# A change to a kernel

A Trainium2 kernel in Tile. Each change is traced through the code before it is run; then its result is given, and at the end why.

## The inputs

From the reference program:

~~~python
D_MODEL = 1024
BATCH = 1
SEQ = 256
DEPTH = 1
GRID_W = 64
CTX_LEN = 256
HEAD_DIM = 64
ROPE_THETA = 10000.0
NORM_EPS = 1e-6
F32 = jnp.float32
A_HEADS = 4
A_QK = HEAD_DIM
A_V = 2 * HEAD_DIM
A_QBLOCK = 128
B_HEADS = 4
B_DK = HEAD_DIM // 2
B_DV = HEAD_DIM
B_GATE_RANK = 16
B_GATE_TAU = 16.0
B_CHUNK = 64
C_HEADS = 4
C_DH = HEAD_DIM
NA_ROWS = 8
NA_COLS = 16
A_WIDTH = A_HEADS * A_V
B_WIDTH = B_HEADS * B_DV
C_WIDTH = C_HEADS * C_DH
MIX_WIDTH = A_WIDTH + B_WIDTH + C_WIDTH
IN_SIZES = (A_HEADS * 2 * A_QK, A_HEADS * 2 * A_QK, A_WIDTH,
            B_HEADS * B_DK, B_HEADS * B_DK, B_WIDTH, B_WIDTH, 2 * B_GATE_RANK,
            C_WIDTH, C_WIDTH, C_WIDTH)
IN_WIDTH = sum(IN_SIZES)
N_GROUPS = 4
EXPERTS_PER_GROUP = 8
N_EXPERTS = N_GROUPS * EXPERTS_PER_GROUP
TOP_K = 2
EXPERT_HIDDEN = 512
MOE_BLOCK = 128
DEPTH_2 = 2
CHUNK = 64
Q_BLOCK = 128
EPS = 1e-6
A_HEADS_2 = 8
A_NOPE = 64
A_ROPE = 32
A_VDIM = 64
A_QLORA = 256
A_KVLORA = 128
B_DIM = 64
POOL_CH = 64
def setup_inputs(seed=0):
    out = dict(first_inputs(seed))
    for name, value in second_inputs(seed + 1).items():
        if name != "x":
            out[name + "_2"] = value
    return out
def setup_inputs(seed=0):
    import zlib
    import numpy as np
    out = dict(_drawn_inputs(seed))
    spreads = {}
    factors = {'diff_sub_g': 3.909,
     'gla_b_decay': 3.305,
     'gla_norm_g': 5.83,
     'na_rel_bias': 50.343,
     'b_router_group': 7.248,
     'b_router_expert': 3.128,
     'q_norm_g_2': 3.09,
     'kv_norm_g_2': 3.105,
     'b_group_2': 8.0,
     'b_expert_2': 2.843,
     'final_g_2': 21.352,
     'pool_scale_2': 3.116}
    for name, (base, spread) in spreads.items():
        noise = np.random.default_rng([zlib.crc32(name.encode()), seed]).standard_normal(out[name].shape)
        drawn = base * np.exp(spread * noise) if base else spread * noise
        out[name] = jnp.asarray(drawn.astype(out[name].dtype))
    for name, factor in factors.items():
        out[name] = (out[name] * factor).astype(out[name].dtype)
    return out
~~~

## The kernel

This version passes the check below. Parts that the changes do not touch are left out, as marked.

~~~python
import math
from contextlib import ExitStack
import numpy as np
import concourse.bass as bass
import concourse.tile as tile
from concourse import mybir
from concourse._compat import with_exitstack
F32 = mybir.dt.float32
F32R = mybir.dt.float32r
I32 = mybir.dt.int32
AF = mybir.ActivationFunctionType
OP = mybir.AluOpType
# ... lines 13 to 23 left out
SEQ_A = "A k0 B s0 s1 C k1 t0 D i0 E t1 F i1 t2 G p0 H t3 p1"
# ... lines 25 to 30 left out
class Block:
    def __init__(self, kind, first, n, at=0, spare=False):
        self.kind, self.first, self.n, self.at, self.spare = kind, first, n, at, spare
        self.width = 128 // n
def _plan(start, statics, wide, early, wides, pairs, late):
    lead = statics // wide
# ... lines 37 to 39 left out
    blocks = [Block("static", start + wide * i, wide) for i in range(lead)] + quads[:early]
    for r, halves in enumerate(wides):
        blocks += [Block("rank", r, 1, 128 * i) for i in range(halves)]
    blocks += [Block("rank", len(wides) + 2 * i, 2) for i in range(pairs)] + quads[early:]
    main = len(blocks)
    blocks += [Block("rank", len(cap) + 2 * i, 2, spare=True) for i in range(SPARE // 2)]
    return start, statics, lead, blocks, main, len(cap), cap
PLAN = {1: _plan(8, 4, 2, 3, (2, 1), 2, 2), 2: _plan(8, 8, 4, 0, (), 4, 4)}
# ... lines 48 to 56 left out
def _consts_main():
    i_ = np.arange(128)
    ident = np.eye(128)
# ... lines 60 to 70 left out
    for k in (1, 2):
        st0, ns, lead, _, _, nr, cap = PLAN[k]
# ... lines 73 to 75 left out
        pad[:32, 24 + k] = 128 // (ns // lead) * static
        pad[:32, 72 + 32 * k:72 + 32 * k + nr] = np.array(cap)[None, :]
    return np.concatenate([ident, strict, iota1, rev8, pad], 1).astype(np.float32)
CM = {"ident": (0, 128), "strict": (128, 256), "iota1": (256, 512), "rev8": (512, 520), "key1": (520, 521),
# ... lines 80 to 82 left out
N_CM = 712
# ... lines 84 to 94 left out
    same = (u // 64) == (s // 64)
# ... lines 96 to 123 left out
    st = np.concatenate([s0, s1], 1)
# ... lines 125 to 135 left out
C2 = {"cos": (0, 256), "sin": (256, 512), "mla": (512, 896), "st": (896, 1280), "neg": (1280, 1664),
      "tri": (1664, 1792), "band": (1792, 1792 + 4 * 384)}
VEC = {}
def _vec_slots():
# ... lines 140 to 146 stand in the diff
N_VEC = _vec_slots()
def layout(inputs):
    g = {k: np.asarray(v) for k, v in inputs.items()}
    a = {}
    a["x"] = g["x"].reshape(256, 1024)
    a["ctx"] = g["ctx"].reshape(2, 128, 1024).transpose(1, 0, 2).reshape(128, 2048)
    wm = g["w_mod"][0]
    a["wmod"] = wm[:, 2048:].reshape(8, 128, 2, 2048).transpose(2, 0, 1, 3)
    a["wmod0"] = wm[:, :2048].reshape(8, 128, 2, 8, 128).transpose(3, 1, 0, 2, 4)
    bg = np.zeros((128, 2, 512), np.float32)
    bm = g["b_mod"][0].reshape(3, 4, 512)[1:]
    for i in range(4):
        bg[32 * i:32 * i + 2] = bm[None, :, i]
    a["bg"] = bg.reshape(128, 1024)
# ... lines 161 to 166 left out
    a["win"] = np.stack([w[:, order[n]].reshape(8, 128, 256).transpose(1, 0, 2) for n in WIN_BLOCKS])
# ... lines 168 to 170 left out
    a["wgb"] = wg.reshape(8, 128, 64).transpose(1, 0, 2)
# ... lines 172 to 174 left out
        wd[32 * d + 16] = g["gla_b_decay"][0, d]
    a["wdec"] = wd
    a["wout"] = g["w_out"][0].reshape(2, 4, 128, 2, 512).transpose(3, 0, 2, 1, 4).reshape(4, 128, 4, 512)
    a["up1"] = g["w_expert_up"][0].reshape(32, 4, 2, 128, 1024).transpose(0, 1, 3, 2, 4)
# ... lines 179 to 185 stand in the diff
        wr.append(np.concatenate([g["w_group_2"][l], g["w_expert_2"][l]], 1))
        br.append(np.concatenate([g["b_group_2"][l], g["b_expert_2"][l]]))
    wr = [r.reshape(8, 128, 36).transpose(1, 0, 2).reshape(128, 288) for r in wr]
    a["wr1"] = wr[0]
    win2, wuq2, wsm2 = [], [], []
    for l in range(2):
        w = g["w_in_2"][l]
        kr = np.tile(np.arange(384, 416), 4)
        blocks = [np.arange(0, 256), np.concatenate([np.arange(256, 384), kr])]
        blocks += [np.arange(416 + 256 * i, 416 + 256 * (i + 1)) for i in range(4)]
        win2.append(np.stack([w[:, b].reshape(8, 128, 256).transpose(1, 0, 2) for b in blocks]))
        uq = g["w_uq_2"][l].reshape(256, 8, 96)
        nope = uq[:, :, :64].reshape(256, 512)
# ... lines 199 to 201 left out
        wuq2.append(np.concatenate([nope, rope.reshape(256, 256)], 1).reshape(2, 128, 768).transpose(1, 0, 2))
        ukv = g["w_ukv_2"][l].reshape(128, 8, 128)
# ... lines 204 to 206 left out
        pw = pw.reshape(2, 128, 128).transpose(1, 0, 2).reshape(128, 256)
        wsm2.append(np.concatenate([ukv[:, :, :64].reshape(128, 512), ukv[:, :, 64:].reshape(128, 512), pw,
                                    wr[1 + l]], 1))
    a["win2"], a["wuq2"], a["wsm2"] = np.stack(win2), np.stack(wuq2), np.stack(wsm2)
    a["wout2"] = g["w_out_2"].reshape(2, 2, 4, 128, 2, 512).transpose(0, 4, 1, 3, 2, 5).reshape(2, 4, 128, 4, 512)
    v = np.zeros((128, N_VEC), np.float32)
    def put(name, arr):
        o0, o1 = VEC[name]
        v[:arr.shape[0], o0:o1] = arr
    def col(vec):
        return vec.reshape(-1, 128).T
# ... lines 218 to 223 stand in the diff
    put("ggla", np.tile(g["gla_norm_g"][0], 2)[:, None])
    one = np.zeros((128, 1), np.float32)
    one[16] = one[48] = 1.0
    put("one", one)
    a["br"] = np.stack(br).reshape(1, 108)
    for l in range(2):
        put(f"n1g{l}", col(g["norm1_g_2"][l]))
        put(f"n2g{l}", col(g["norm2_g_2"][l]))
        put(f"qg{l}", col(g["q_norm_g_2"][l]))
        put(f"kvg{l}", col(g["kv_norm_g_2"][l]))
# ... lines 234 to 240 stand in the diff
    dc = np.clip(c[None, :] - c[:, None], -15, 15) + 15
    st = np.clip(c - 8, 0, 48)
    ok = (c[None, :] >= st[:, None]) & (c[None, :] < st[:, None] + 16)
    idx = np.where(ok, dr * 31 + dc, 15 * 31)
    rp = np.concatenate([g["na_rel_bias"][0].reshape(4, 15 * 31), np.full((4, 1), NEG, np.float32)], 1)
    a["bias"] = rp[:, idx].reshape(4, 2, 128, 256).transpose(2, 0, 1, 3)
    a["cm"], a["c1"], a["c2"] = _consts_main(), _consts_first(), _consts_second()
# ... lines 248 to 250 left out
class Stream:
    def __init__(self, nc, pool, slots, queue=None):
        self.nc, self.pool, self.free = nc, pool, list(slots)
        self.queue = queue or nc.sync
        self.specs, self.ready = [], []
        self.want, self.held = 0, []
        self.kinds = {}
    def unit(self, slot, dt=F32):
        u = Unit()
        u.slot = slot
        if self.kinds.get(slot, (None,))[0] != dt:
# ... lines 262 to 264 left out
    def add(self, src, dst=None):
        self.specs.append((src, dst))
    def pump(self):
        while self.specs:
            src, dst = self.specs[0]
            if dst is not None:
                self.queue.dma_start(dst, src)
                self.specs.pop(0)
                continue
            if not self.free:
                return
            if callable(src):
# ... lines 277 to 288 stand in the diff
    def reserve(self, n):
        self.want += n
    def borrow(self, dt=F32):
        return self.unit(self.held.pop(0), dt)
    def release(self, *units):
        for u in units:
            if self.want:
                self.want -= 1
                self.held.append(u.slot)
            else:
                self.free.append(u.slot)
        self.pump()
class K:
    pass
def _flat1(ap):
    n = len(ap.shape)
    ap = ap.rearrange("e p a b -> (e p) a b") if n == 4 else ap.rearrange("e p a -> (e p) a")
    return _flat(ap)
def _flat(ap):
    n = len(ap.shape)
# ... lines 309 to 313 left out
def hybrid_kernel(ctx: ExitStack, tc: tile.TileContext, A, out, dbg=None):
    nc = tc.nc
    pe, act, dve, pool = nc.tensor, nc.scalar, nc.vector, nc.gpsimd
    cons = ctx.enter_context(tc.tile_pool(name="cons", bufs=1))
    ringp = ctx.enter_context(tc.tile_pool(name="ringp", bufs=1))
    ctx.enter_context(tc.manual_schedule())
    def dump(name, ap):
        if dbg is not None and name in dbg:
            nc.gpsimd.dma_start(dbg[name], ap)
    def mark(label):
        if dbg is not None and "_mark" in dbg:
            dbg["_mark"](label)
    S = Stream(nc, ringp, range(RING - LENT - 1))
    lent = [S.unit(RING - LENT + i, F32R if i < 8 else F32) for i in range(LENT)]
    X = Unit()
    def take_x(u):
        X.u, X.t = u, u.t.rearrange("p (a d) -> p a d", a=2)
    take_x(S.unit(RING - LENT - 1))
    vecs = cons.tile([128, N_VEC], F32, name="vecs")
    cm = cons.tile([128, N_CM], F32, name="cm")
    S.add(A["vecs"], vecs)
    S.add(A["x"].rearrange("(a p) d -> p a d", p=128), X.t)
    S.add(A["cm"], cm)
    S.add(A["ctx"])
    S.add(_flat(A["wmod0"][0]))
    def stream_first(wgb, small):
        S.add(_flat(A["win"][0]))
        S.add(_flat(A["wgb"]), wgb)
        for u in range(1, 8):
            S.add(_flat(A["wmod0"][u]))
        for src, dst in small:
            S.add(src, dst)
        S.add(A["c1"])
        for b in range(1, 12):
            S.add(_flat(A["win"][b]))
            if 2 <= b < 10:
                S.add(A["wmod"][0, b - 2])
            if b == 9:
                S.add(A["bg"])
        S.add(_flat(A["bias"]))
        for u in range(8):
            S.add(A["wmod"][1, u])
        for u in range(4):
            S.add(_flat(A["wout"][u]))
    routes = {}
    def expert(R, u):
# ... lines 360 to 365 stand in the diff
        rank = blk.first + i
        def get():
            if key not in routes:
                return None
            R = routes[key]
            ap = _flat1(src[bass.ds(expert(R, rank), 1)][(slice(None),) + sub])
            if rank < 2:
                return ap
            if "n" not in R.regs:
                nr = PLAN[key[0]][5]
                R.regs["n"] = nc.values_load(R.info[0:1, nr + SPARE + 1:nr + SPARE + 2], engines=[ENG.SP], min_val=0,
                                             max_val=32)
            return ap, R.regs["n"] > rank
        return get
    def add_moe(key, ups, dns, nu, nd):
        _, _, lead, blocks, NL, _, _ = PLAN[key[0]]
# ... lines 382 to 400 stand in the diff
                if b == 0:
                    S.add(A["c2"][:, 0:1792])
                if b == 1:
                    S.add(_flat(A["wuq2"][l]))
                    S.add(A["wsm2"][l])
            S.add(A["c2"][:, 1792:])
# ... lines 407 to 413 stand in the diff
        return cm[:, CM[n][0]:CM[n][1]]
    ident = cmc("ident")
    ones = cons.tile([128, 128], F32, name="ones")
    dve.memset(ones, 1.0)
# ... lines 418 to 432 left out
    def inv_root(wk, v, n, tag, tiles=None):
# ... lines 434 to 451 left out
    def transpose_cols(ps, src, dst, scale, bias, off):
        for dp in range(4):
            pt = bank(ps)
            for i in range(2):
                for a in range(2):
                    pe.transpose(pt[:, i * 256 + a * 128:i * 256 + (a + 1) * 128],
                                 src[:, a, (2 * dp + i) * 128:(2 * dp + i + 1) * 128], ident)
            for i in range(2):
# ... lines 460 to 462 left out
                if i == 0:
                    if bias is None:
                        act.activation(o, s, AF.Copy, scale=scale[:, dt:dt + 1])
                    else:
                        act.activation(o, s, AF.Identity, scale=scale[:, dt:dt + 1], bias=bias[:, dt:dt + 1])
                elif bias is None:
                    dve.tensor_scalar(o, s, scale[:, dt:dt + 1], None, op0=OP.mult)
                else:
                    dve.tensor_scalar(o, s, scale[:, dt:dt + 1], bias[:, dt:dt + 1], op0=OP.mult, op1=OP.add)
# ... lines 472 to 478 left out
    def blk(t, a, hf):
        return t[:, a, hf * 512:(hf + 1) * 512]
    def inv_rms(wk, ss, n, shape, tag):
        r = wk.tile(shape, F32, name="rs" + tag)
        act.activation(r, ss, AF.Ln, scale=1.0 / n, bias=epst)
# ... lines 484 to 495 left out
    def out_begin(ps, mixT, order):
        O = K()
        O.mixT, O.order, O.n = mixT, order, 0
        O.us = [S.take() for _ in range(4)]
# ... lines 500 to 510 left out
    def out_route(kind, O, E, finish, wr, brow, xT, tmp, spent):
        ss = cons.tile([128, 6], F32, name="ss")
        def finished(po, a, sl, j):
            finish(a, sl, po)
            act.activation(po, X.t[:, a, sl], AF.Square, scale=1.0 / 32, accum_out=ss[:, j:j + 1])
# ... lines 516 to 520 left out
        R.nh = 2 if kind == 1 else 1
        ps = R.es.enter_context(tc.tile_pool(name="psM" + E.name, bufs=1, space=PSUM))
        R.hu, R.lu = S.borrow(F32R), S.borrow(F32R)
# ... lines 524 to 529 left out
        R.mm = lambda: tag("mm", bufs=4 - R.nh)
        R.up = lambda: tag("up", R.nh * 512)
        R.y = [None] * 4
        def start_y(j):
            R.y[j] = bank(E.ps, "po" if j < 2 else "tr")
            pe.matmul(R.y[j], lhsT=ident, rhs=X.t[:, j // 2, j % 2 * 512:j % 2 * 512 + 512], start=True, stop=False,
                      skip_group_check=True)
        def group(a, c0, n, j):
            po = R.mm()[:, 0:n]
# ... lines 539 to 541 left out
        def trans(a, k0, n, on_act):
            pt = bank(E.ps, "tr")
            for j in range(n):
                k = k0 + j
                pe.transpose(pt[:, j * 128:(j + 1) * 128], X.t[:, a, k * 128:(k + 1) * 128], ident)
# ... lines 547 to 572 left out
        def choose(a):
# ... lines 574 to 581 left out
            rev8 = cmc("rev8").rearrange("p (g e) -> p g e", g=1).to_broadcast(s8)
            rev4 = cmc("rev8")[:, 0:4]
            dve.reduce_max(gm, lg, axis=AX.X)
            dve.reduce_max(m1, le, axis=AX.X)
            dve.scalar_tensor_tensor(ogf, lg, gm, rev4, op0=OP.is_equal, op1=OP.mult)
            dve.tensor_tensor(o1, le, m1.to_broadcast(s8), op=OP.is_equal)
            dve.reduce_max(gb, ogf, axis=AX.X)
            dve.tensor_mul(o1, o1, rev8)
            dve.tensor_scalar(ogf, ogf, gb, None, op0=OP.is_equal)
            dve.reduce_max(mb, o1, axis=AX.X)
            dve.tensor_mul(rg, rev8, og.to_broadcast(s8))
            dve.tensor_tensor(o1, o1, mb.to_broadcast(s8), op=OP.is_equal)
# ... lines 594 to 668 left out
    def first_phase():
        with ExitStack() as es:
            wk = es.enter_context(tc.tile_pool(name="wkA", bufs=1))
# ... lines 672 to 679 left out
            lam = spareq[:, 256:384].rearrange("p (a b) -> p a b", a=2)
# ... lines 681 to 694 left out
            blocks = []
# ... lines 696 to 725 left out
            xn = b1.t.rearrange("p (a d) -> p a d", a=2)
# ... lines 727 to 765 left out
            def h_piece(dt):
                hf = wh.tile([128, 512], F32, name="hf", bufs=2)
                for i in range(2):
                    sl = slice(i * 256, (i + 1) * 256)
                    act.activation(hf[:, sl], xrs[dt // 4][:, dt % 4, sl], AF.Identity, scale=G1[:, dt, i:i + 1],
                                   bias=modT[:, 0, dt, i:i + 1])
# ... lines 772 to 987 left out
            st, kj, at = [None, None], {}, {}
# ... lines 989 to 1080 left out
            bias = Unit()
# ... lines 1082 to 1257 left out
    def moe_phase(kind, l, R, final=None):
        _, _, lead, blocks, NL, NR, _ = PLAN[kind]
        NS = NR + SPARE
        hid = 512 if kind == 1 else 256
        nf = hid // 128
        uw = 2 * hid
        nh = uw // 512
        key = (kind, l)
        with ExitStack() as es:
            wx = es.enter_context(tc.tile_pool(name=f"wkX{kind}{l}", bufs=1))
            wk = es.enter_context(tc.tile_pool(name=f"wkM{kind}{l}", bufs=1))
            es.callback(R.es.close)
            mm, y = R.mm, R.y
            mark("route")
            scale = G2 if kind == 1 else vec(f"n2g{l}")
            bias = None
            if kind == 1:
                bias = wx.tile([128, 8], F32, name="bias2")
# ... lines 1276 to 1286 left out
            def sel_p(g):
                P = wk.tile([128, 2, 256], F32R, name="P")
                i = 2 * g
                while i < min(2 * g + 2, len(blocks)):
                    blk, m = blocks[i], 1
                    if i == 2 * g and i + 1 < len(blocks) and blk.at == 0:
                        nxt = blocks[i + 1]
                        if (nxt.kind, nxt.n, nxt.at, nxt.first) == (blk.kind, blk.n, 0, blk.first + blk.n):
                            m = 2
                    n, w, c = m * blk.n, blk.width, (i - 2 * g) * 128
                    sh = [128, n, w]
                    io = iota[:, blk.at:blk.at + w].rearrange("p (o r) -> p o r", o=1).to_broadcast(sh)
                    tab = rpm if blk.kind == "static" else R.rp
                    for a in range(2):
                        src = tab[:, a, blk.first:blk.first + n]
                        dve.tensor_tensor(P[:, a, c:c + n * w].rearrange("p (e r) -> p e r", e=n), io,
                                          src.rearrange("p (e o) -> p e o", o=1).to_broadcast(sh), op=OP.is_equal)
# ... lines 1304 to 1306 left out
            def sel_g(g):
                P = grp[g][0].bitcast(F32)
                p = mm()
                pair = blocks[2 * g:2 * g + 2]
                for b, blk in enumerate(pair):
                    tab, w = (R.Gf if blk.kind == "static" else R.G), blk.width
                    for e in range(blk.n):
                        o = p[w * e:w * e + w, 2 * b:2 * b + 2]
                        c = 128 * b + w * e
                        for a in range(2):
                            pe.matmul(o, lhsT=P[:, a, c:c + w], rhs=tab[:, a, blk.first + e], start=(a == 0),
                                      stop=(a == 1))
                nb = len(pair)
# ... lines 1320 to 1322 left out
            def gather(g, dp):
                P, _, xg = grp[g]
                p = mm()
# ... lines 1326 to 1334 left out
                for i in range(2):
                    dt = 2 * dp + i
                    o = p[:, i * 256:(i + 1) * 256]
                    s, b = scale[:, dt:dt + 1], (bias[:, dt:dt + 1] if kind == 1 else 0.0)
                    if i == 0:
                        act.activation(xg[:, dt], o, AF.Identity if kind == 1 else AF.Copy, scale=s, bias=b)
                    elif kind == 1:
# ... lines 1342 to 1356 left out
            dve.tensor_scalar(key1, cn, 32.0, cmc(f"key{kind}")[0:32], op0=OP.mult, op1=OP.subtract)
            dve.tensor_scalar(kd, ident[0:32, 0:32], key1, None, op0=OP.mult)
            def rank_experts():
                p = mm()
# ... lines 1361 to 1365 left out
                dve.reduce_sum(rank, cmp, axis=AX.X)
                dve.tensor_scalar(ind[:, 0:NR], cmc("dyn")[0:32, 0:NR], rank, None, op0=OP.is_equal)
                dve.tensor_mul(caps, ind[:, 0:NR], cmc(f"cap{kind}")[0:32, 0:NR])
                dve.reduce_sum(capv, caps, axis=AX.X)
                dve.tensor_add(capv, capv, cmc(f"off{kind}")[0:32])
                dve.tensor_scalar(th, cmc(f"thr{kind}")[0:32], capv, cn, op0=OP.add, op1=OP.is_lt)
                dve.reduce_sum(nu[:, 0:1], th, axis=AX.X)
                dve.tensor_scalar(nu[:, 1:2], key1, 0.5, None, op0=OP.is_gt)
            def place_units():
                pu = mm()
                pe.matmul(pu[0:32, 0:1], lhsT=strict[0:32, 0:32], rhs=nu[:, 0:1], start=True, stop=True)
                pe.matmul(pu[0:1, 4:6], lhsT=ones[0:32, 0:1], rhs=nu, start=True, stop=True)
                for a in range(2):
                    pe.transpose(pu[0:32, 128 + a * 128:256 + a * 128], rpm[:, a], ident)
# ... lines 1380 to 1383 left out
                R.rT = wk.tile([32, 256], F32, name="yh")
# ... lines 1385 to 1393 left out
            def gates():
                dg = wx.tile(s4, F32, name="dg")
                dve.tensor_sub(dg, lg, gm.to_broadcast(s4))
# ... lines 1397 to 1401 left out
                dve.reduce_sum(pg.rearrange("p a x o -> p a (x o)"), dg.rearrange("p a g o -> p a (g o)"), axis=AX.X)
                w1 = wx.tile(s4, F32, name="w1")
                dve.tensor_scalar(w1, e2, 1.0, None, op0=OP.add)
                dve.tensor_mul(w1, w1, pg.to_broadcast(s4))
# ... lines 1406 to 1408 left out
                dve.tensor_mul(o1, o1, w1.to_broadcast(s8))
                dve.tensor_mul(o2, o2, e2.to_broadcast(s8))
# ... lines 1411 to 1415 left out
                dve.tensor_copy(R.Gf[:, :, :, 0], cmc("tok").rearrange("p (a o) -> p a o", o=1).to_broadcast([128, 2, 32]))
            def publish():
                pq = mm()
# ... lines 1419 to 1421 left out
                routes[key] = R
                S.pump()
            def tables():
                pq = mm()
                for a in range(2):
# ... lines 1427 to 1430 left out
                    pe.transpose(pq[0:32, 256 + a * 128:384 + a * 128], R.Gd[:, a], ident)
# ... lines 1432 to 1435 left out
            def unit_gates():
                pw = mm()
# ... lines 1438 to 1442 left out
                dve.tensor_copy(R.G[:, :, :, 0], cmc("tok").rearrange("p (a o) -> p a o", o=1).to_broadcast([128, 2, NS]))
            st = {}
            per = 2 if kind == 1 else 4
            def shared(p):
                return p < len(blocks) and blocks[p].at > 0
            class Ring:
# ... lines 1449 to 1451 left out
                def units(self, p, tag, n):
                    if shared(p):
                        return self.kept.pop(tag)
                    if (p, tag) == (lead - 1, "down") and self.S is S:
                        return self.kept.pop("ahead")
                    us = [self.S.take() for _ in range(n)]
                    if (p, tag) == (lead - 2, "down") and self.S is S:
                        self.kept["ahead"] = [self.S.take() for _ in range(n)]
# ... lines 1460 to 1462 left out
                def done(self, p, us):
                    if not shared(p + 1):
                        self.S.release(*us)
                def up(self, p, dt, hf):
                    if dt % per == 0 and hf == 0:
                        self.us = self.units(p, ("up", dt), blocks[p].n)
                    return [u.t.rearrange("p (k c) -> p k c", k=per)[:, dt % per, hf * 512:(hf + 1) * 512]
                            for u in self.us]
                def up_done(self, p, dt):
                    if dt % per == per - 1:
                        self.done(p, self.us)
                def down(self, p, f, hf):
# ... lines 1475 to 1480 stand in the diff
                    self.done(p, self.ds)
            def reload(p, slots):
                sub = Stream(nc, ringp, slots, pool)
                sub.kinds = S.kinds
                first = blocks[p].first
                es = [nc.values_load(R.info[0:1, u:u + 1], engines=[ENG.Pool], min_val=0, max_val=31)
                      for u in (first, first + 1)]
                ups, dns = (A["up1"], A["dn1"]) if kind == 1 else (A["gu2"][l], A["dn2"][l])
                for src, n in ((ups, 8 // per), (dns, nf // 2)):
                    for i in range(n):
                        for e in es:
                            sub.add(_flat1(src[bass.ds(e, 1)][:, i]))
                sub.pump()
                return Ring(sub)
            def pair_mm(out, x_of, ws, start, stop):
                w = 128 // len(ws)
                for e, wt in enumerate(ws):
                    pe.matmul(out[w * e:w * e + w], lhsT=x_of(w * e, w * e + w), rhs=wt, start=start, stop=stop)
            def up(p, src, hooks=()):
# ... lines 1500 to 1503 left out
                for h in hooks.get(-1, ()):
                    h()
                for dt in range(8):
                    for hf in range(nh):
                        pair_mm(pu[:, hf * 512:(hf + 1) * 512], lambda a, b: xg[:, dt, c + a:c + b], src.up(p, dt, hf),
                                dt == 0, dt == 7)
                    src.up_done(p, dt)
                    for h in hooks.get(dt, ()):
# ... lines 1512 to 1517 left out
            def tr(p):
                s = st[p]
                pt = mm()
                for f in range(nf):
                    pe.transpose(pt[:, f * 128:(f + 1) * 128], s.hd[:, f * 128:(f + 1) * 128], ident)
                s.hT = wk.tile([128, nf, 128], F32, name="hdT")
                act.activation(s.hT.rearrange("p f s -> p (f s)"), pt[:, 0:hid], AF.Copy)
# ... lines 1525 to 1527 left out
            def split_y(p, hf, pd):
                s = st[p]
                end = p == NL - 1 and hf == 1
                yh = wk.tile([128, 512], F32R, name="P" if end else "yh")
                yl = wk.tile([128, 512], F32R, name="xg" if end else "yl")
                if kind == 1:
                    dve.scalar_tensor_tensor(pd, pd, s.gt, gmod[:, hf * 512:(hf + 1) * 512], op0=OP.mult, op1=OP.mult)
                    act.activation(yh, pd, AF.Copy)
                    dve.tensor_sub(yl, pd, yh.bitcast(F32))
                else:
                    act.activation(yh, pd, AF.Copy, scale=s.gt)
                    dve.scalar_tensor_tensor(yl, pd, s.gt, yh.bitcast(F32), op0=OP.mult, op1=OP.subtract)
                s.y[hf] = (yh, yl)
            def down(p, src):
                s = st[p]
                s.y, pds = {}, {}
                last = p == NL - 1
                m = 2 if last else nf
                for z in range(0, nf, m):
                    for hf in range(2):
                        if z == 0:
                            pds[hf] = mm()
                        for f in range(z, z + m):
                            pair_mm(pds[hf], lambda a, b: s.hT[:, f, a:b], src.down(p, f, hf), f == 0, f == nf - 1)
                            if hf == 1 and f == (nf - 1 if last else nf // 2):
                                scat(p, ALL[0:2])
# ... lines 1554 to 1559 stand in the diff
                    for i in range(2):
                        pe.matmul(y[2 * a + hf], lhsT=s.sm[:, a * 128:(a + 1) * 128], rhs=s.y[hf][i], start=False,
                                  stop=True, skip_group_check=True)
            def spare(p, nun):
                if p == len(blocks):
                    return
                with tc.If(nun > 2 * (p - NL)):
# ... lines 1567 to 1570 left out
                    hT = area[:, 1024:1024 + hid].rearrange("p (f s) -> p f s", f=nf)
# ... lines 1572 to 1576 left out
                    pg = mm()
                    c0 = 128 * b
                    for e in range(2):
                        for a in range(2):
                            c = c0 + 64 * e
                            pe.matmul(pg[64 * e:64 * e + 64, 0:2], lhsT=P.bitcast(F32)[:, a, c:c + 64],
                                      rhs=R.G[:, a, blocks[p].first + e], start=(a == 0), stop=(a == 1))
# ... lines 1584 to 1588 left out
                    for dt in range(8):
                        for hf in range(nh):
                            pair_mm(pu[:, hf * 512:(hf + 1) * 512], lambda u, v: xg[:, dt, c0 + u:c0 + v],
# ... lines 1592 to 1595 left out
                    pt = mm()
                    for f in range(nf):
                        pe.transpose(pt[:, f * 128:(f + 1) * 128], hd[:, f * 128:(f + 1) * 128], ident)
                    act.activation(hT.rearrange("p f s -> p (f s)"), pt[:, 0:hid], AF.Copy)
                    for hf in range(2):
                        pd = mm()
                        for f in range(nf):
                            pair_mm(pd, lambda u, v: hT[:, f, u:v], src.down(p, f, hf), f == 0, f == nf - 1)
                        if kind == 1:
                            dve.scalar_tensor_tensor(yt, pd, gt[:, 1:2], gmod[:, hf * 512:(hf + 1) * 512],
                                                     op0=OP.mult, op1=OP.mult)
                        else:
                            dve.tensor_scalar(yt, pd, gt[:, 1:2], None, op0=OP.mult)
                        for a in range(2):
                            pe.matmul(y[2 * a + hf], lhsT=smw[:, a * 128:(a + 1) * 128], rhs=yt, start=False,
                                      stop=True, skip_group_check=True)
# ... lines 1612 to 1617 stand in the diff
                               3: [gates, first[3]], 5: [tables], 7: [unit_gates]}
            else:
                first_hooks = {-1: [first[0], rank_experts, first[1]], 1: [place_units], 3: [publish, first[2]],
                               4: [gates, first[3]], 6: [tables], 7: [unit_gates]}
            ring_src = Ring(S)
            ng = (NL + 1) // 2
            ALL = [(0, 0), (1, 0), (0, 1), (1, 1)]
            for p in range(NL + 1):
                g = p // 2
                if p == NL - 2:
# ... lines 1628 to 1634 stand in the diff
                    break
                if p > 0 and p % 2 == 0 and g + 1 < ng:
                    sel_p(g + 1)
                if p == 0:
                    up(p, ring_src, first_hooks)
                    sel_p(1)
                    sel_g(0)
                else:
                    up(p, ring_src)
                for z in range(2):
                    if p % 2 == 1 and g + 1 < ng:
                        for dp in (2 * z, 2 * z + 1):
                            gather(g + 1, dp)
                    if p >= 2 and z == 0:
                        scat(p - 2, ALL[2:])
                if p % 2 == 1 and g + 1 < ng:
                    sel_g(g + 1)
# ... lines 1652 to 1665 stand in the diff
            junk = {}
            def square(a, i, hf, on_act):
                x, o = y[2 * a + hf] if i == 0 else blk(X.t, a, hf), ss[:, a, i, hf:hf + 1]
                if on_act not in junk:
                    junk[on_act] = mm()
                if on_act:
                    act.activation(junk[on_act], x, AF.Square, scale=1.0 / 32, accum_out=o)
# ... lines 1673 to 1678 stand in the diff
                    dve.tensor_mul(blk(X.t, a, hf), y[2 * a + hf], fgu.t[:, hf * 512:(hf + 1) * 512])
            square(0, 0, 0, True)
            keep(1, 0)
            square(1, 0, 0, True)
# ... lines 1683 to 1691 left out
                square(1, 1, 1, False)
            dve.scalar_tensor_tensor(v[:, :, 0:1], ss[:, :, 0, 0:1], EPS, ss[:, :, 0, 1:2], op0=OP.add, op1=OP.add)
            if nv == 2:
                dve.tensor_add(v[:, :, 1:2], ss[:, :, 1, 0:1], ss[:, :, 1, 1:2])
# ... lines 1696 to 1703 stand in the diff
            if final == 1:
                xn = R.lu.t.rearrange("p (a d) -> p a d", a=2)
                for a, hf in ((0, 0), (0, 1), (1, 0), (1, 1)):
# ... lines 1707 to 1714 stand in the diff
        with ExitStack() as es:
            wk = es.enter_context(tc.tile_pool(name=f"wkB{l}", bufs=1))
            E = banks(f"B{l}")
            ps = E.ps
# ... lines 1719 to 1723 left out
            hl = S.borrow(F32R)
            sets = [[S.borrow(F32R) for _ in range(2)] for _ in range(2)]
            hT = [u.t.rearrange("p (k t) -> p k t", k=8) for u in (hu, hl)]
            ready = []
            def prep():
# ... lines 1729 to 1732 left out
                u = S.take()
                hi, lo = (v.t for v in sets[n % 2])
                halves = [slice(q * 1024, (q + 1) * 1024) for q in range(2)]
                for sl in halves:
                    act.activation(hi[:, sl], u.t[:, sl], AF.Copy)
                def low():
                    for sl in halves:
                        dve.tensor_sub(lo[:, sl], u.t[:, sl], hi[:, sl])
                    S.release(u)
# ... lines 1742 to 1746 left out
            S.reserve(5)
            low = prep()
            c2u = S.take()
            for a in range(2):
                dve.tensor_scalar(dg[:, a], ident, R.vrt[a][-1], None, op0=OP.mult)
            g1 = vec(f"n1g{l}")
            for dp in range(4):
                pt = bank(ps)
                for i in range(2):
                    for a in range(2):
                        pe.matmul(pt[:, i * 256 + a * 128:i * 256 + (a + 1) * 128],
                                  lhsT=X.t[:, a, (2 * dp + i) * 128:(2 * dp + i + 1) * 128], rhs=dg[:, a], start=True,
                                  stop=True)
                dts = [(dt, pt[:, i * 256:(i + 1) * 256]) for i, dt in enumerate((2 * dp, 2 * dp + 1))]
                for dt, v in dts:
                    act.activation(hT[0][:, dt], v, AF.Copy, scale=g1[:, dt:dt + 1])
                for dt, v in dts:
                    dve.scalar_tensor_tensor(hT[1][:, dt], v, g1[:, dt:dt + 1], hT[0][:, dt], op0=OP.mult,
                                             op1=OP.subtract)
            low()
            if l == 0:
                for a in range(2):
                    pool.tensor_scalar(X.t[:, a], X.t[:, a], R.vrt[a][0], None, op0=OP.mult)
            mark("inprojB")
            def block():
# ... lines 1772 to 1774 left out
                if prep.n == 2:
                    hold.uq, hold.usm = S.take(), S.take()
                return w
            def proj_d():
                w = block()
                p = bank(ps)
                for i, (pw, ph) in enumerate(TERMS):
                    for f in range(2):
                        for dt in range(8):
                            pe.matmul(p[:, f * 256:(f + 1) * 256], lhsT=w[pw][:, dt, f * 128:(f + 1) * 128],
                                      rhs=hT[ph][:, dt], start=(i == 0 and f == 0 and dt == 0),
                                      stop=(i == 2 and dt == 7), skip_group_check=True)
                return p
            def proj_t(st, a):
                if a == 0:
                    st.w, st.p = block(), bank(ps)
                for dt in range(8):
                    mm3(st.p[:, a * 256:(a + 1) * 256], lambda z: st.w[z][:, dt],
                        lambda z: hT[z][:, dt, a * 128:(a + 1) * 128], dt == 0, dt == 7, flip=True)
# ... lines 1794 to 1801 left out
            xu = S.borrow()
# ... lines 1803 to 1805 left out
            ku = S.borrow()
# ... lines 1807 to 1812 left out
            au = S.borrow()
# ... lines 1814 to 1819 left out
            for i in range(2):
                dve.scalar_tensor_tensor(cq[:, i], pcq[:, i * 256:(i + 1) * 256], vec(f"qg{l}")[:, i:i + 1], rq,
                                         op0=OP.mult, op1=OP.mult)
            dve.scalar_tensor_tensor(ckv, pkv[:, 0:256], vec(f"kvg{l}"), rk, op0=OP.mult, op1=OP.mult)
            cosv, sinv = c2c("cos"), c2c("sin")
            def rope(src, n):
                sw = swt
                dve.stream_shuffle(sw[:, 0:n], src, SWAP)
                cb = cosv.rearrange("p (o t) -> p o t", o=1).to_broadcast([128, n, 256])
                sb = sinv.rearrange("p (o t) -> p o t", o=1).to_broadcast([128, n, 256])
# ... lines 1830 to 1833 left out
            dve.tensor_add(kT[64:96, 0:4], krw[64:96].to_broadcast([32, 4, 256]), sw[64:96, 0:1].to_broadcast([32, 4, 256]))
# ... lines 1835 to 1869 left out
            g2 = vec(f"n2g{l}").rearrange("p (k o) -> p k o", o=1).to_broadcast([128, 8, 36])
# ... lines 1871 to 1873 left out
            S.release(uq)
            bu = S.borrow()
# ... lines 1876 to 1881 left out
            S.release(usm, xu)
            mla = c2c("mla")
            mu = S.borrow()
            mixT = mu.t.rearrange("p (a t) -> p a t", a=8)
            mark("mla")
            def pv(h, slot, vals, pT, odd_done):
# ... lines 1888 to 1892 left out
                pair = ((0, hold.pT), (1, pT))
                for m, v in pair:
# ... lines 1895 to 1897 left out
                for m, v in pair:
# ... lines 1899 to 1902 left out
            def mla_item(h):
# ... lines 1904 to 1909 left out
                def soft():
# ... lines 1911 to 1914 left out
                    for i, sl in enumerate((slice(0, 256), slice(256, 384))):
                        dve.reduce_max(nm[:, i:i + 1], e[:, sl], axis=AX.X, negate=True)
                        act.activation(e[:, sl], e[:, sl], AF.Exp, bias=nm[:, i:i + 1], accum_out=sm[:, i:i + 1])
# ... lines 1918 to 1922 left out
                def fin():
                    p = bank(ps, "tr")
                    for i, c in enumerate((256, 0, 128)):
                        pe.transpose(p[:, i * 128:(i + 1) * 128], t.e[:, c:c + 128], ident)
# ... lines 1927 to 1931 left out
            def stick_item(h):
# ... lines 1933 to 1943 left out
                def soft():
# ... lines 1945 to 1950 left out
                    act.activation(sp, sp, AF.Ln, bias=1.0)
# ... lines 1952 to 1967 left out
            def pool_part(gp):
# ... lines 1969 to 1976 left out
                def second():
                    p = bank(ps, "tr")
                    pe.matmul(p[:, 0:256], lhsT=wsm[:, gp * 128:(gp + 1) * 128], rhs=dT, start=True, stop=True)
                    act.activation(mixT[:, 6 + gp], p[:, 0:256], AF.Copy, scale=vec(f"ps{l}")[:, gp:gp + 1])
# ... lines 1981 to 1985 left out
            def do_u(a):
                p = proj_t(ust, a)
                dve.tensor_copy(ut[:, a], p[:, a * 256:(a + 1) * 256])
                if a == 1:
                    bandu.u = S.take()
                    S.release(hu, hl, *sets[0], *sets[1])
# ... lines 1992 to 2002 left out
            S.reserve(2)
            S.release(ku, c2u, bandu.u, au, bu)
            mark("outprojB")
            dump(f"mixT2{l}", mixT)
            def finish(a, sl, po):
                dve.tensor_add(X.t[:, a, sl], X.t[:, a, sl], po)
            return out_route(2, hold.O, E, finish, wrk, brow[:, 1 + l], lu.t, lu.t, ([mu], [lu]))
    R = first_phase()
    R = moe_phase(1, 0, R, 0)
    for l in range(2):
# ... lines 2013 to 2019 stand in the diff
    from concourse.bass_utils import run_bass_kernel_spmd as _run
    a = layout(inputs)
    nc = _bacc.Bacc("TRN2", target_bir_lowering=False, num_devices=1, dynamic_dma_scratch_size=SCRATCH)
    arrays, args = {}, {}
    for name in _NAMES:
        arrays[f"in_{name}_dram"] = a[name]
        args[name] = nc.dram_tensor(f"in_{name}_dram", a[name].shape, F32, kind="ExternalInput").ap()
    o = nc.dram_tensor("out_0_dram", (256, 1024), F32, kind="ExternalOutput").ap()
# ... lines 2028 to 2030 left out
    return r.results[0]["out_0_dram"].reshape(1, 256, 1024)
~~~

## The check

Each version is built for the chip and then run in the instruction-level simulator with its race detector on. The run must end, and the outputs must be finite and agree with the reference within bounds. A version can fail by a data race, a semaphore race, a deadlock, NaN or inf, wrong values, a read of memory that it has not written, or a refusal by the build. The simulator fills memory that was never written with NaN and refuses most reads of bytes that still belong to an earlier tile. Tile gives a tile its slot at its first write; tiles of one tag take their slots in the order in which the code first writes them, while other ready work may be reordered; a deadlock over slots is found when the kernel is built. The race detector takes semaphore waits and drains, with what follows from them, as order. Queue order serves between TensorE's matmuls and transposes, except in the row-tile case below; on another engine it does not order a compute instruction's write after an earlier compute instruction's read, whatever the distance. It also counts as data races, when nothing orders them, two engines on one PSUM bank and 32-partition quadrant, reads included; two matmuls from different row tiles of one tiling mode into one bank and quadrant; and two Pool instructions in which different Q7 cores both read or both write the same 16 partitions, the cores being counted from each operand's start partition. A wait on an engine's compute instruction covers its earlier compute instructions. Most reads of SBUF or PSUM bytes last written under another tensor's name are refused, padding included.

## Change 1, to the kernel above

~~~diff
--- before.py
+++ after.py
@@ -140,7 +140,7 @@
     o = 0
     for n, s in [("c", 16), ("bmod", 48), ("g1", 8), ("g2", 8), ("gsub", 1), ("ggla", 1), ("one", 1),
                  ("n1g0", 8), ("n1g1", 8), ("n2g0", 8), ("n2g1", 8), ("qg0", 2), ("qg1", 2), ("kvg0", 1),
-                 ("kvg1", 1), ("ps0", 2), ("ps1", 2)]:
+                 ("kvg1", 1), ("ps0", 2), ("ps1", 2), ("fg0", 8), ("fg1", 8)]:
         VEC[n] = (o, o + s)
         o += s
     return o
@@ -179,7 +179,7 @@
     a["dn1"] = g["w_expert_down"][0].reshape(32, 2, 2, 128, 1024).transpose(0, 1, 3, 2, 4)
     gu = np.concatenate([g["w_gate_2"].reshape(2, 32, 1024, 256), g["w_up_2"].reshape(2, 32, 1024, 256)], 3)
     a["gu2"] = gu.reshape(2, 32, 2, 4, 128, 512).transpose(0, 1, 2, 4, 3, 5)
-    a["dn2"] = g["w_down_2"].reshape(2, 32, 2, 128, 1024).transpose(0, 1, 3, 2, 4)[:, :, None]
+    a["dn2"] = g["w_down_2"].reshape(2, 32, 2, 128, 2, 512).transpose(0, 1, 3, 4, 2, 5).reshape(2, 32, 1, 128, 2, 1024)
     wr = [np.concatenate([g["w_router_group"][0], g["w_router_expert"][0]], 1)]
     br = [np.concatenate([g["b_router_group"][0], g["b_router_expert"][0]])]
     for l in range(2):
@@ -218,6 +218,8 @@
     cc = np.stack([g["c"].reshape(8, 128), g["c_ctx"].reshape(8, 128)], -1)
     put("c", cc.transpose(1, 0, 2).reshape(128, 16))
     put("bmod", col(g["b_mod"][0]))
+    put("fg0", col(g["final_g"]))
+    put("fg1", col(g["final_g_2"]))
     put("g1", col(g["norm1_g"][0]))
     put("g2", col(g["norm2_g"][0]))
     put("gsub", col(g["diff_sub_g"][0]))
@@ -234,7 +236,6 @@
         put(f"ps{l}", col(g["pool_scale_2"][l]))
     a["vecs"] = v
     a["lam"] = g["diff_lambda"][0].reshape(1, 256)
-    a["fg"] = np.stack([g["final_g"], g["final_g_2"]])[:, None, :]
     t = np.arange(256)
     r, c = t // 64, t % 64
     dr = r[None, :] - r[:, None] + 7
@@ -277,12 +278,14 @@
                 src = src()
                 if src is None:
                     return
-            cond = None
-            if isinstance(src, tuple):
-                src, cond = src
             self.specs.pop(0)
             u = self.unit(self.free.pop(0))
-            self.queue.dma_start(u.t[:, :src.shape[1]], src, **({} if cond is None else {"cond": cond}))
+            at = 0
+            for part in src if isinstance(src, list) else [src]:
+                ap, cond = part if isinstance(part, tuple) else (part, None)
+                w = ap.shape[1]
+                self.queue.dma_start(u.t[:, at:at + w], ap, **({} if cond is None else {"cond": cond}))
+                at += w
             self.ready.append(u)
     def take(self):
         return self.ready.pop(0)
@@ -360,6 +363,15 @@
         if u not in R.regs:
             R.regs[u] = nc.values_load(R.info[0:1, u:u + 1], engines=[ENG.SP], min_val=0, max_val=31)
         return R.regs[u]
+    def halves(key, src, blk, i, half):
+        pair = [piece(key, src, blk, i + j, (0,)) for j in range(2)]
+        def get():
+            got = [p() for p in pair]
+            if got[0] is None:
+                return None
+            got = [v if isinstance(v, tuple) else (v, None) for v in got]
+            return [(ap[:, 1024 * half:1024 * half + 1024], cond) for ap, cond in got]
+        return get
     def piece(key, src, blk, i, sub):
         if blk.kind == "static":
             return _flat(src[blk.first + i][sub])
@@ -382,19 +394,26 @@
         def add(p, src, n):
             if blocks[p].at:
                 return
+            if key[0] == 2 and p == NL - 1 and src is dns:
+                for hf in range(2):
+                    for e in (0, 2):
+                        S.add(halves(key, src, blocks[p], e, hf))
+                return
             for i in range(n):
                 for e in range(blocks[p].n):
                     S.add(piece(key, src, blocks[p], e, (i,)))
         for p in range(NL + 1):
+            ahead = key[0] == 2 and p == NL - 1
+            if ahead:
+                add(p - 1, dns, nd)
             if p < NL:
                 add(p, ups, nu)
-            if p > 0 and p != lead:
+            if p > 0 and p != lead and not ahead:
                 add(p - 1, dns, nd)
             if p == lead - 1:
                 add(p, dns, nd)
     def stream_rest():
         add_moe((1, 0), A["up1"], A["dn1"], 4, 2)
-        S.add(A["fg"][0].to_broadcast([128, 1024]))
         for l in range(2):
             for b in range(6):
                 S.add(_flat(A["win2"][l, b]))
@@ -407,7 +426,6 @@
             for u in range(4):
                 S.add(_flat(A["wout2"][l, u]))
             add_moe((2, l), A["gu2"][l], A["dn2"][l], 2, 1)
-        S.add(A["fg"][1].to_broadcast([128, 1024]))
     def vec(n):
         return vecs[:, VEC[n][0]:VEC[n][1]]
     def cmc(n):
@@ -1475,6 +1493,11 @@
                     n = blocks[p].n
                     if f == 0 and hf == 0:
                         self.ds = self.units(p, "down", n * (nf // 2))
+                    if kind == 2 and p == NL - 1:
+                        return [self.ds[2 * hf + e // 2].t.rearrange("p (e f c) -> p e f c", e=2, f=2)[:, e % 2, f]
+                                for e in range(4)]
+                    if kind == 2:
+                        return [u.t.rearrange("p (h f c) -> p h f c", h=2, f=2)[:, hf, f] for u in self.ds]
                     return [u.t.rearrange("p (k c) -> p k c", k=2)[:, f % 2, hf * 512:(hf + 1) * 512]
                             for u in self.ds[f // 2 * n:f // 2 * n + n]]
                 def down_done(self, p):
@@ -1554,6 +1577,16 @@
                         if z + m == nf:
                             split_y(p, hf, pds[hf])
                 src.down_done(p)
+            def down_half(p, src, hf):
+                s = st[p]
+                if hf == 0:
+                    s.y = {}
+                pd = mm()
+                for f in range(nf):
+                    pair_mm(pd, lambda a, b: s.hT[:, f, a:b], src.down(p, f, hf), f == 0, f == nf - 1)
+                split_y(p, hf, pd)
+                if hf == 1:
+                    src.down_done(p)
             def scat(p, blocks):
                 s = st[p]
                 for a, hf in blocks:
@@ -1612,6 +1645,19 @@
                     src.down_done(p)
                     act.preload_act_table_set("natural_log_exp_and_others")
                     spare(p + 1, nun)
+            fgs = {}
+            def final_row():
+                if final is None:
+                    return
+                fgs[0] = S.borrow()
+                col = vec(f"fg{final}")
+                for hf in range(2):
+                    pf = mm()
+                    for k in range(4):
+                        pe.matmul(pf[:, k * 128:(k + 1) * 128],
+                                  lhsT=col[:, 4 * hf + k:4 * hf + k + 1].to_broadcast([128, 128]), rhs=ident, start=True,
+                                  stop=True)
+                    act.activation(fgs[0].t[:, hf * 512:(hf + 1) * 512], pf, AF.Copy)
             first = [lambda dp=dp: gather(0, dp) for dp in range(4)]
             if kind == 1:
                 first_hooks = {-1: [first[0], rank_experts, first[1]], 0: [place_units], 1: [publish, first[2]],
@@ -1628,7 +1674,14 @@
                     nun = nc.values_load(R.info[0:1, NS:NS + 1], engines=[ENG.PE, ENG.Activation, ENG.DVE, ENG.Pool],
                                          min_val=0, max_val=SPARE)
                 if p == NL - 1:
-                    S.reserve(5 if final == 1 else 6)
+                    S.reserve({0: 7, 1: 6}.get(final, 6))
+                    if kind == 2:
+                        down(p - 1, ring_src)
+                if p == NL and kind == 2:
+                    down_half(p - 1, ring_src, 0)
+                    down_half(p - 1, ring_src, 1)
+                    scat(p - 1, ALL[0:2])
+                    break
                 if p == NL:
                     scat(p - 2, ALL[2:])
                     down(p - 1, ring_src)
@@ -1652,14 +1705,16 @@
                 if p == NL - 1:
                     act.preload_act_table_set("natural_log_exp_and_others")
                     spare(NL, nun)
-                if p > 0:
+                    final_row()
+                if p > 0 and not (kind == 2 and p == NL - 1):
                     down(p - 1, ring_src)
                 tr(p)
+                if kind == 2 and p == NL - 1:
+                    scat(p - 1, ALL[2:])
             scat(NL - 1, ALL[2:])
             mark("moe_end")
             take_x(S.borrow())
-            if final is not None:
-                fgu = S.take()
+            fgu = fgs.get(0)
             nv = 2 if final == 0 else 1
             ss = wx.tile([128, 2, nv, 2], F32, name="ssf")
             v, r, t = (cons.tile([128, 2, nv], F32, name=f"f{c}{nv}") for c in "vrt")
@@ -1673,6 +1728,8 @@
                 else:
                     dve.scalar_tensor_tensor(junk[on_act], x, 1.0 / 1024, x, op0=OP.mult, op1=OP.mult, accum_out=o)
             def keep(a, hf):
+                if final == 1 and hf == 1:
+                    return
                 if final is None:
                     dve.tensor_copy(blk(X.t, a, hf), y[2 * a + hf])
                 else:
@@ -1696,8 +1753,6 @@
                 dve.scalar_tensor_tensor(v[:, :, 1:2], v[:, :, 0:1], EPS, v[:, :, 1:2], op0=OP.mult, op1=OP.add)
             inv_root(wx, v, 2 * nv, "", (r, t))
             vrt = [[r[:, a, i:i + 1] for i in range(nv)] for a in range(2)]
-            if final is not None:
-                S.release(fgu)
             mark("final")
             R.lu = S.unit(R.lu.slot)
             R.vrt = vrt
@@ -1707,8 +1762,11 @@
                     if hf == 0:
                         act.activation(blk(xn, a, hf), blk(X.t, a, hf), AF.Copy, scale=vrt[a][0])
                     else:
-                        dve.tensor_scalar(blk(xn, a, hf), blk(X.t, a, hf), vrt[a][0], None, op0=OP.mult)
+                        dve.scalar_tensor_tensor(blk(xn, a, hf), y[2 * a + hf], vrt[a][0], fgu.t[:, 512:1024], op0=OP.mult,
+                                                 op1=OP.mult)
                         nc.sync.dma_start(out[a * 128:(a + 1) * 128], xn[:, a])
+            if final is not None:
+                S.release(fgu)
             return R
     def second_phase(l, R):
         hu, lu = R.hu, R.lu
@@ -2013,7 +2071,7 @@
         R = second_phase(l, R)
         R = moe_phase(2, l, R, 1 if l == 1 else None)
 _NAMES = ["x", "ctx", "wmod", "wmod0", "win", "wgb", "wdec", "wout", "up1", "dn1", "gu2", "dn2", "wr1", "br", "win2", "wuq2", "wsm2",
-          "wout2", "vecs", "lam", "bg", "fg", "bias", "cm", "c1", "c2"]
+          "wout2", "vecs", "lam", "bg", "bias", "cm", "c1", "c2"]
 def kernel(**inputs):
     import concourse.bacc as _bacc
     import concourse.tile as _tile
~~~

### Trace

**Step 1. The hunks, in order.**
- `_vec_slots`: adds `fg0` and `fg1`, 8 columns each.
- `layout`: `dn2` becomes half-major; `put("fg0"/"fg1")` is added; `a["fg"]` goes.
- `Stream.pump`: a source may be a list of parts, laid side by side in one unit.
- `halves`: two experts, one 1024-column half each.
- `add_moe`: for key 2 and the last block, downs come as four mixed units; downs of NL-2 are queued ahead of ups of NL-1. The `fg` loads go.
- `Ring.down`: new views for kind 2.
- `down_half`: one half of a down projection, PSUM tag through `mm()`.
- `final_row`: borrows a unit and builds the norm row by TensorE.
- Main loop: reserve 7/6/6; kind 2 calls `down(p - 1)` at the top of p == NL-1; p == NL is rewritten.
- Loop tail: `final_row()`, the late `down` is skipped, `scat(p - 1, ALL[2:])` comes after `tr`.
- Final: `fgu` from `fgs`, `keep` skips hf 1, output reads `y`, release moves later. `_NAMES` loses `fg`.

**Step 2. Does the dn2 layout match its views?** The reshape gives (l, e, f, p, hf, c), and the transpose gives (l, e, p, hf, f, c), stored as [.., 128, 2, 1024]. Per partition that is hf*1024 + f*512 + c, which `"p (h f c)"` with h=2, f=2 reads back as `[:, hf, f]`. A spare block loaded by `reload` gets the full 2048 columns and takes the same branch. Consistent.

**Step 3. Do the mixed units match?** `add` emits (hf0,e0), (hf0,e2), (hf1,e0), (hf1,e2). `ap[:, 1024*half:...]` is [f c] of that half; two parts fill 0..1023 and 1024..2047. `self.ds[2 * hf + e // 2]` with `"p (e f c)"[:, e % 2, f]` picks e=3, hf=1 from ds[3], second part. That is correct, given that the last block has four experts. `quads` is built in lines left out; the visible `for e in (0, 2)` and `range(4)` assume it.

**Step 4. Does stream order match take order?** Kind 2 has lead 8//4 = 2 and four pairs, followed by quads; with late = 4 taken as their number, NL = 10. At p=8 the stream has ups 8, downs 7. At p=9 it has downs 8, ups 9. At p=10 it has downs 9. The loop consumes up(8), down(7); then down(8), up(9); then `down_half` of 9. The orders agree.

**Step 5. Are the early down's inputs ready?** `down(8)` at the top of p=9 reads `s.hT` of block 8, written by `tr(8)` at the end of p=8. The `hdT` tile is rewritten only by `tr(9)`, later. This holds.

**Step 6. What happens to the `yh`/`yl` tiles when `down(8)` moves?** They come from `wk`, opened with `bufs=1`, by `wk.tile([128, 512], F32R, name="P" if end else "yh")` and the same for `yl`. No `bufs` override stands there. `end` holds only for block NL-1 at hf 1. So every earlier half shares one slot for `yh` and one for `yl`.

A middle trip, p=5: `up(5)`, then in z=0 `scat(3, ALL[2:])` reads `st[3].y[1]`. After that `down(4)` runs: `split_y(4, 0)` takes the slot, `scat(4, ALL[0:2])` reads it, and `split_y(4, 1)` takes it again. That last pair stays live until `scat(4, ALL[2:])` at p=6. One slot suffices, because the scatter of block p-2 precedes the down of block p-1.

Trip p=8: `up(8)`, `scat(6, ALL[2:])`, `down(7)`. The last act of `down(7)` is `split_y(7, 1)`, so `yh` now holds block 7's half 1. `tr(8)` follows.

Trip p=9 after the change:
- `S.reserve(...)`, then `down(8)`: projection matmuls, then `split_y(8, 0)`, which asks for a new `yh` tile and writes it with `act.activation(yh, pd, ...)`.
- `scat(8, ALL[0:2])` on TensorE reads that new tile.
- `split_y(8, 1)` asks for another.
- `up(9)`.
- Only then, z=0: `if p >= 2 and z == 0: scat(p - 2, ALL[2:])`, which is `scat(7, ALL[2:])` and reads `st[7].y[1]`.

**Step 7. Does anything scatter block 7's half 1 earlier?** The printed calls of `scat` are the one in `down` with ALL[0:2], the z=0 call, the new tail call with `p - 1` = 8, and those at p == NL and after the loop. None touches block 7, half 1 before `down(8)`. At p=8 the tail call is gated by `p == NL - 1`. The question stays open against the code.

**Step 8. What does the slot do?** The old `yh` is released after all its accessors, including the TensorE matmuls of `scat(7, ALL[2:])`. The first write of block 8's `yh` needs the slot, so it waits for those matmuls. They stand on TensorE behind `scat(8, ALL[0:2])`, which reads block 8's `yh` and so waits for that write. `tc.manual_schedule()` is in force, so the written order is taken as the issue order; the Trainium skill states that matmuls start and complete in program order. Hence: ACT write of new `yh` → waits for scat(7) → behind scat(8, 0:2) → waits for the ACT write. The cycle closes with no dependence on data or timing. Even were TensorE's order free, `split_y(8, 1)` and the same slot's history would only repeat the demand. `yl`, written by VectorE, has the same cycle.

**Step 9. Correction to step 8's aside.** With free reordering scat(7) could be hoisted, since its inputs are ready; the cycle rests on program order, which the manual schedule indicates. No other printed line loosens it.

**Step 10. The remaining places.** `scat(8, ALL[2:])` after `tr(9)` precedes `down_half(9, 0)`, so the later reuse is ordered; half 1 of block 9 goes to `P` and `xg`. `final_row`: `col` broadcast times `ident` yields col's value per token along columns, 4×128 = 512 fp32, one bank. The output's `scalar_tensor_tensor` takes one PSUM tensor and one SBUF tensor, which is legal. Reserve grows by one for each borrowed row, and releases of `up` units precede the borrow. The slot list of `spare` lies in lines left out. Conditional halves keep older bytes of a unit when skipped, as whole units did; which slot history applies depends on RING, left out.

**Step 11. Weighing.** Layouts, stream order and the norm row agree. The early `down(NL - 2)` overtakes `scat(NL - 3, ALL[2:])` while both use the single `yh`/`yl` slot. That is certain on the written order and is met at the build, ahead of any value check. The forecast is a deadlock over slots.

Verdict before the run: it deadlocks (chance of passing: 6 in 100).

### Result

The version deadlocked.

~~~text
DeadlockException: Deadlock detected!
Tile yh_7880 (needed by I-7882, InstActivation from kernel.py::1561) is waiting for a slot of tag 'yh' (without tag= or offset=, a tile's tag is its name) of pool 'wkM20' (bufs=1); all of that tag's slots are held by yh_7856.
If the tiles on a line above must be live at the same time, raise bufs= for their tag or give some of them another tag.
  line 2086, in kernel: with _tile.TileContext(nc) as tc:
~~~

## Trying a fix

Steps 6 and 8 found it: in wkM20 (kind 2, layer 0), yh_7880 is block 8's first half, written by activation I-7882, and yh_7856 block 7's second. Its scatter must precede the early down; block 8's second half should likewise leave before spare, whose left-out lines likely reuse tags.

~~~diff
--- before.py
+++ after.py
@@ -1677,4 +1677,5 @@
                     S.reserve({0: 7, 1: 6}.get(final, 6))
                     if kind == 2:
+                        scat(p - 2, ALL[2:])
                         down(p - 1, ring_src)
                 if p == NL and kind == 2:
@@ -1700,5 +1701,5 @@
                             gather(g + 1, dp)
                     if p >= 2 and z == 0:
-                        scat(p - 2, ALL[2:])
+                        scat(p - 1 if kind == 2 and p == NL - 1 else p - 2, ALL[2:])
                 if p % 2 == 1 and g + 1 < ng:
                     sel_g(g + 1)
@@ -1710,6 +1711,4 @@
                     down(p - 1, ring_src)
                 tr(p)
-                if kind == 2 and p == NL - 1:
-                    scat(p - 1, ALL[2:])
             scat(NL - 1, ALL[2:])
             mark("moe_end")
~~~

Block 7's second half is scattered before block 8 asks for yh and yl, and block 8's second half right after up(9), so both slots are free before spare, as before the change. Every half is still scattered once. Left-out lines may hide a second fault: spare units chosen from held slots, conditional halves over older bytes, or the column broadcast as a stationary operand. These keep the odds moderate. Chance of passing: 70 in 100.

The patched version passed the check.

The pass confirms that the written order closed the cycle; the patched version was not run on a chip. The patch cures the fault and keeps the early down. It gives up `up(9)` between block 7's last split and its scatter, and the change's place for block 8's scatter after `tr(9)`. That second move guesses at what `spare` uses. "Block 8" and "block 7" rest on NL = 10, likewise from left-out lines.

## Why change 1 failed

Tiles of one tag share its `bufs` slots, here one, by the message and by `wk` opened with `bufs=1`. The old tile's last reader therefore has to be issued ahead of anything on its queue that waits for the new tile's first write. Before the change each trip wrote `scat(p - 2, ALL[2:])` ahead of `down(p - 1, ring_src)`, which kept that order for both `yh` and `yl`.

On a chip. The build stops while the instructions are being ordered, so no program exists and nothing reaches a chip.

The trace in hindsight. The forecast was right. Steps 6 to 8 decided it: one `yh` slot, the early `down`, and the last reader behind it.

Step 8 has one false aside, "would only repeat the demand": with TensorE free to reorder, the ready scatter could go first and release the slot. Step 9 corrects this, and the result settles its doubt about the written order.

Step 4's NL = 10 rests on left-out lines ("late = 4 taken as their number"), as does step 3's reading of four experts in the last block. Neither decides the cycle, which follows from NL-3, NL-2 and NL-1.

The message names `yh` only, so step 8's matching `yl` cycle follows from the code and was not shown by itself. Step 10's concern about older bytes under skipped conditional halves brought no failure in the patched version; whether the check's inputs skip any such half is not shown.

To carry over. When a producer call is moved earlier in a software-pipelined loop, check every tag that it writes. The last reader of the tile whose slot is reused (with `bufs=1`, the previous tile) must not stand on its own queue behind the new tile's first write, nor behind an instruction that waits for that write, directly or through other queues.
